# A change to a kernel

A Trainium2 kernel in raw Bass. Each change is traced through the code before it is run; then its result is given, and at the end why.

## The inputs

From the reference program:

~~~python
D_MODEL = 1024
BATCH = 1
SEQ = 512
DEPTH = 1
GRID_W = 64
CTX_LEN = 256
N_HEADS = 8
N_KV_HEADS = 2
HEAD_DIM = 64
WINDOW = 128
BLOCK = 128
ROPE_BASE = 10000.0
M_HEADS = 4
M_DIM = 128
CHUNK = 128
CONV_W = 3
ATT_WIDTH = N_HEADS * HEAD_DIM
KV_WIDTH = N_KV_HEADS * HEAD_DIM
M_WIDTH = M_HEADS * M_DIM
MIX_WIDTH = ATT_WIDTH + M_WIDTH
IN_SPLITS = (ATT_WIDTH, KV_WIDTH, KV_WIDTH, M_WIDTH, M_WIDTH, M_WIDTH, M_WIDTH, 4 * M_HEADS)
IN_COLS = sum(IN_SPLITS)
N_EXPERTS = 16
EXPERT_FF = 512
CAPACITY = 2
EPS = 1e-6
NEG = -1e30
f32 = jnp.float32
DEPTH_2 = 2
A_HEADS = 8
IDX_HEADS = 4
IDX_DIM = 64
TOPK_MAX = 256
B_HEADS = 4
B_VDIM = 2 * HEAD_DIM
D_A = A_HEADS * HEAD_DIM
D_B = B_HEADS * B_VDIM
FFN_HIDDEN = -(-8 * D_MODEL // (3 * 256)) * 256
ROPE_THETA = 10000.0
DENSE_Q_BLOCK = 128
SPARSE_Q_BLOCK = 32
POS_OFFSET_MAX = 4096
D_IN = sum(IN_WIDTHS)
_drawn_inputs = setup_inputs
def setup_inputs(seed=0):
    out = dict(first_inputs(seed))
    for name, value in second_inputs(seed + 1).items():
        if name != "x":
            out[name + "_2"] = value
    return out
def setup_inputs(seed=0):
    import zlib
    import numpy as np
    out = dict(_drawn_inputs(seed))
    spreads = {}
    factors = {'norm1_w': 6.505,
     'norm2_w': 5.445,
     'q_norm_w': 8.0,
     'k_norm_w': 8.0,
     'sink': 8.0,
     'mlstm_norm_w': 5.97,
     'a_q_norm_2': 8.0,
     'a_k_norm_2': 8.0,
     'idx_k_norm_2': 5.566,
     'b_q_norm_2': 5.604,
     'b_k_norm_2': 6.222,
     'b_subln_2': 12.657,
     'ffn_norm_2': 2.829}
    for name, (base, spread) in spreads.items():
        noise = np.random.default_rng([zlib.crc32(name.encode()), seed]).standard_normal(out[name].shape)
        drawn = base * np.exp(spread * noise) if base else spread * noise
        out[name] = __import__('jax').numpy.asarray(drawn.astype(out[name].dtype))
    for name, factor in factors.items():
        out[name] = (out[name] * factor).astype(out[name].dtype)
    return out
~~~

## The kernel

This version passes the check below. Parts that the changes do not touch are left out, as marked.

~~~python
import numpy as np
import concourse.bass as bass
from concourse import mybir
from contextlib import ExitStack
F32 = mybir.dt.float32
F32R = mybir.dt.float32r
I32 = mybir.dt.int32
ALU = mybir.AluOpType
ACT = mybir.ActivationFunctionType
X = mybir.AxisListType.X
NEG = -1e30
EPS = 1e-6
CST = {}
def constants():
    parts = []
    def put(name, a):
        full = np.zeros((128, a.shape[1]), np.float32)
        full[:a.shape[0]] = a
        CST[name] = (sum(p.shape[1] for p in parts), a.shape[1])
        parts.append(full)
# ... lines 21 to 23 left out
    put("ones", np.ones((128, 128), np.float32))
    put("strict", (i[:, None] < i[None]).astype(np.float32))
    put("iota", np.tile(np.arange(64, dtype=np.float32), (128, 1)))
    z = np.zeros((128, 128), np.float32)
# ... lines 28 to 34 stand in the diff
    ang = np.concatenate([(tok // 64).astype(f)[:, None] * freqs, (tok % 64).astype(f)[:, None] * freqs], 1)
    cos, sin = np.cos(ang.astype(np.float64)).astype(f), np.sin(ang.astype(np.float64)).astype(f)
    c2 = np.concatenate([cos, cos], 1).reshape(4, 128, 64).transpose(1, 0, 2).reshape(128, 256)
# ... lines 38 to 43 stand in the diff
    put("token", i[:, None] + 128.0 * np.arange(4)[None])
    put("tokens", np.tile(np.arange(512, dtype=np.float32), (128, 1)))
    return np.concatenate(parts, 1).astype(f)
# ... lines 47 to 53 left out
class Signal:
    def __init__(self, sem):
        self.sem, self.n, self.at, self.counted = sem, 0, {}, False
    def up(self, ins, *events):
        self.n += 1
        ins.then_inc(self.sem, 1)
        for e in events:
            if self.counted:
                assert self.at[e] >= self.n, e
            else:
                self.at[e] = self.n
        return (self.sem, self.n)
    def __getitem__(self, event):
        return (self.sem, self.at[event] if self.counted else self.at.get(event, 0))
# ... lines 68 to 75 left out
class Queue:
    def __init__(self, e):
        self.e, self.met = e, {}
    def wait_ge(self, sem, value):
        if self.met.get(sem.name, 0) < value:
            self.e.wait_ge(sem, value)
            self.met[sem.name] = value
class Banks:
    def __init__(self, T, first=0, n=8, shared=None):
        self.T, self.i, self.first, self.n = T, 0, first, n
        self.held, self.emptied = (shared.held, shared.emptied) if shared else (set(), [[] for _ in range(8)])
    def one(self):
        b = self.i % self.n
        while self.first + b in self.held:
            b = (b + 1) % self.n
        self.i = b + 1
        self.held.add(self.first + b)
        return self.first + b
# ... lines 94 to 100 left out
    def clear(self, *banks):
        for b in banks:
            for signal, event in self.emptied[b]:
                self.T.wait_ge(*signal[event])
    def give(self, b, *events):
        self.held.discard(b)
        self.emptied[b] = events
# ... lines 108 to 110 left out
def body(nc, d, out, ctx):
    def sb(name, shape, dt=F32):
        return ctx.enter_context(nc.sbuf_tensor(name, shape, dt))
    def sem(name):
        return ctx.enter_context(nc.semaphore(name))
    PS = ctx.enter_context(nc.psum_tensor("PS", [128, 4096], F32))
    def ps(b, n=512, m=128):
        return PS[0:m, 512 * b:512 * b + n]
    kept = CST["tokens"][0]
    cx = -(-nc.sbuf_base // 32) * 32
# ... lines 121 to 124 left out
    ident = C("ident")
    XT = sb("XT", [128, 8, 512])
# ... lines 127 to 131 left out
    hx = nc.sbuf_base
    sb("halves", [128, 8192])
# ... lines 134 to 139 stand in the diff
    XROWS = nc.dram_tensor("rows_dram", (512, 1024), F32, kind="Internal").ap()
    VT = sb("VT", [128, 256])
# ... lines 142 to 149 left out
    NRAW, NHL, NRX = 4, 3, 7
# ... lines 151 to 155 left out
        return nc.alloc_sbuf_tensor_at(name, [128, n], dt, offset=base + 4 * at)
# ... lines 157 to 159 left out
    FM, RX, RT = mem("FM", 0, 10752), mem("RX", 10752, 6144), mem("RT", 16896, 4096, F32R)
# ... lines 161 to 165 left out
    FF = mem("FF", 6144, 3072)
    W4 = [mem(n, at, 1024, F32R)[:, :] for n, at in (("W4H", 27648), ("W4L", 28672))]
    BUILD = mem("BUILD", 27648, 2048)[:, :].rearrange("p (o n) -> p o n", o=8)
# ... lines 169 to 171 left out
        return nc.alloc_sbuf_tensor_at(name, [128, n], dt, offset=hx + 4 * at)[:, :]
    T3, T2, T4 = (over_halves(n, at, 1024) for n, at in (("T3", 0), ("T2", 1024), ("T4", 2048)))
    XRAW = [over_halves(f"XRAW{j}", 3072 + 1024 * j, 1024) for j in range(4)]
    AF = [[mem(n, at, 2048, F32R)[:, :], more] for n, at, more in
          (("AFH", 9216, mem("AFH2", 29696, 1024, F32R)[:, :]), ("AFL", 11264, over_halves("AFL2", 7168, 1024, F32R)))]
# ... lines 177 to 182 stand in the diff
    LAST = [mem(f"LAST{m}", 20992 + 648 * m if m < 3 else 20240, 648)[:, :] for m in range(4)]
    def in_(t, o, n):
        return t[:, o:o + n]
    class Piece:
        after, gain, twos, needs, freed = None, None, False, None, None
    seq = []
# ... lines 189 to 191 left out
    nslot, nhalf, ring_of_halves = [0], [0], [NHL]
    loads = [0] * (NRAW + NRX)
    def take_half(user):
        h = min(range(ring_of_halves[0]), key=lambda x: half_last[x])
# ... lines 196 to 201 stand in the diff
        for k0 in range(0, w.shape[0] // 128, per):
            q = Piece()
            q.i, q.kc = len(seq), min(per, w.shape[0] // 128 - k0)
# ... lines 205 to 222 left out
            if split:
                m = 1024 if pad else m
                if own:
                    hi, lo = own
                else:
                    hi, lo = (x[:, 0:m] for x in take_half(q))
# ... lines 229 to 237 left out
    J = {}
# ... lines 239 to 252 left out
    rest = lambda j: [[plan(d["w_mod"][0][128 * k:128 * k + 128, 1024 * g:1024 * g + 1024], 1, 1024, False)[0]
# ... lines 254 to 270 left out
    class Place:
        def __init__(self, at, after, until, slot=None, since=0):
            self.at, self.after, self.since, self.until, self.slot, self.last = at, after, since, until, slot, None
    ring = [Place(None, None, 192, (nslot[0] + j) % (NRAW + NRX)) for j in range(NRAW + NRX)]
# ... lines 275 to 283 stand in the diff
    made = [0]
    def expert_piece(w, per, n):
        j = made[0]
        made[0] += 1
        place = min((x for x in PLACES if x.since <= j < x.until), key=lambda x: x.last)
        first, place.last = place.slot is None, j
        i = plan(w, per, n, False, True, at=place.at, place=place.slot)[0]
# ... lines 291 to 300 stand in the diff
        if g:
            J["dn", g - 1] = [both(d["w_down"], g - 1, 128 * k, 1) for k in range(4)]
# ... lines 303 to 305 left out
    PLAIN, GROUPS = 2, 11
# ... lines 307 to 382 left out
    wsem = [sem(f"raw{i}") for i in range(len(loads))]
    s_vr, s_c, s_rb, s_bg, s_x, s_cx, s_out = (sem("s_" + n) for n in ("vr", "c", "rb", "bg", "x", "cx", "out"))
# ... lines 385 to 387 left out
    lo = Either(lo_v, lo_p)
    prod, turned = signal("prod"), signal("turned")
    scored, weighed = signal("scored"), signal("weighed")
    summed = signal("summed")
    copy_v, copy_a = signal("copy_v"), signal("copy_a")
    copied = Either(copy_v, copy_a)
# ... lines 394 to 411 left out
    glu_v, glu_a = signal("glu_v"), signal("glu_a")
    total_v, total_p = signal("total_v"), signal("total_p")
    total_made = Either(total_v, total_p)
    built_n, built_s, built_hi, built_lo = signal("built_n"), signal("built_s"), signal("built_hi"), signal("built_lo")
# ... lines 416 to 418 left out
    for a, names in ((0, (("bmod", d["b_mod"].rearrange("a (k p) -> (a k) p", p=128)),
# ... lines 420 to 433 left out
            r0 = o
# ... lines 435 to 445 stand in the diff
    for l in range(2):
# ... lines 447 to 451 left out
    def vc(name, k, n=1):
        o = VROWS[name]
        return VT[:, o + k:o + k + n]
# ... lines 455 to 462 left out
    RSTR = SM[:, 356:360]
# ... lines 464 to 531 left out
        key, t = ropes[r]
# ... lines 533 to 550 left out
        key, t = ropes[r]
# ... lines 552 to 563 left out
    def programs(T, V, A, G, Y):
        B = Banks(T)
        D = Banks(T, 3, 4, B)
        PB = places
# ... lines 568 to 593 left out
        def dve_lo(upto):
            while nxt["lo_v"] < min(upto, end["lo_v"]):
# ... lines 596 to 599 left out
                if q.pad:
                    V.wait_ge(*zero_p["lo", q.i])
# ... lines 602 to 624 left out
                    zero_p.up(G.e.tensor_copy(q.lo, zero), ("lo", q.i))
# ... lines 626 to 628 left out
        def take(i):
            q = seq[i]
            if q.split:
                T.wait_ge(*hi["w", i])
                T.wait_ge(*lo["w", i])
            else:
                T.wait_ge(wsem[q.slot], q.loaded)
            return q
# ... lines 637 to 640 left out
        def pe_rows(key, pieces, lhs, tiles, ncols, operand, emptied, after, between=lambda n: None):
# ... lines 642 to 749 left out
        def act_rope_rows(r, src):
# ... lines 751 to 755 left out
            else:
                A.wait_ge(*rstd["rows", key[1]])
# ... lines 758 to 771 left out
        def pool_rope(r):
            nh, n0, groups, q, dst = rope(r)
            m2 = row_of(r)[:, 1, 0:64 * nh]
# ... lines 775 to 784 left out
        def dve_rope(r):
# ... lines 786 to 788 left out
            q3, s3 = (x.rearrange("p (h e) -> p h e", e=64) for x in (q, s))
# ... lines 790 to 799 left out
        def dve_rope_end(r):
            key, at = ropes[r]
            nh, n0, groups, q, dst = rope(r)
            s, m2 = row_of(r)[:, 0, 0:64 * nh], row_of(r)[:, 1, 0:64 * nh]
# ... lines 804 to 823 left out
                row_v.up(V.e.tensor_copy(o[:, :, 1, :], o[:, :, 0, :]), (r, "rows"))
# ... lines 825 to 827 left out
                row_v.up(V.e.tensor_copy(o[:, 320:384], o[:, 256:320]), (r, "rows"))
        def pe_rope_turns(upto):
            while nxt_turn["pe"] < upto:
                r = nxt_turn["pe"]
                nxt_turn["pe"] += 1
                T.wait_ge(*row_v[r, "rows"])
# ... lines 834 to 877 left out
        def sync_tokens():
            Y.e.dma_start(xr, d["x"][0].rearrange("(t p) f -> p t f", p=128)).then_inc(s_x, 16)
            Y.e.dma_start(cr, d["ctx"][0].rearrange("(t p) f -> p t f", p=128)).then_inc(s_cx, 16)
        def sync_setup():
            for o, i in rload:
                Y.e.dma_start(o, i).then_inc(s_rb, 16)
# ... lines 884 to 914 left out
            set_v.up(V.e.tensor_scalar(NSINK, R("sink"), -1.0, None, ALU.mult), "sink")
# ... lines 916 to 1019 left out
        def pe_mod_piece(pr, k, b):
            qs = [take(i) for i in J["mod"][pr][k]]
# ... lines 1022 to 1292 left out
                row_p.up(G.e.tensor_tensor(MO[:, t, :], MO[:, t, :], R("mn"), ALU.mult), ("mo", t))
# ... lines 1294 to 1372 left out
        def act_block_split(name, dst, gain=None):
            A.wait_ge(*turned["blk", name])
            split_a.up(A.e.activation(dst, ps(PB["blk", name]).rearrange("p (g n) -> p g n", g=4), ACT.Copy,
                                      scale=1.0 if gain is None else gain), name)
# ... lines 1377 to 1398 left out
        def pe_between1():
            rest = pe_mod_rest()
# ... lines 1401 to 1597 left out
        def rows(dr, ap, a=0, n=1):
# ... lines 1599 to 1608 left out
        def dve_gates():
            def step(ins, *events):
# ... lines 1611 to 1695 left out
        def pe_cells():
# ... lines 1697 to 1729 left out
            for h in range(4):
# ... lines 1731 to 1737 left out
                T.wait_ge(*gate_v["rows"])
# ... lines 1739 to 1749 left out
            T.wait_ge(*copy_v["ones"])
# ... lines 1751 to 1879 left out
        def dve_cells():
            def step(ins, *events):
                V.wait_ge(*cell_v.up(ins, *events))
# ... lines 1883 to 1887 left out
            V.wait_ge(*copy_a["mo", 3])
# ... lines 1889 to 2017 left out
        def dve_add_cols(key, columns, gate, nm=None, SQ=None):
# ... lines 2019 to 2029 left out
        def act_add_cols(key, columns, SQ, stat, nm=None):
# ... lines 2031 to 2041 left out
        def pe_add_cols(key, columns, rhs, operand, SQ, stat, also=lambda m: None):
            def after(m):
# ... lines 2044 to 2055 left out
            mm = mm3(ps(PB["router"]), (q.hi[:, k, :], q.lo[:, k, :]), raw_halves(k), k == 0, k == 7)
# ... lines 2057 to 2066 left out
                mm = T.e.matmul(ps(b, 16), SHIFT["x2"](k).to_broadcast([128, 128]), q.raw[:, k, :], start=(k == 0), stop=(k == 7))
# ... lines 2068 to 2100 left out
        XG = in_(FM, 0, 2048).rearrange("p (r k s) -> p r k s", r=2, k=8)
        GX = in_(FM, 2048, 1024)
        OHT = RT[:, 0:2048].rearrange("p (g n) -> p g n", g=4)
        OH = mem("OH", 28160, 1024, F32R)[:, :].rearrange("p (t s) -> p t s", t=4)
# ... lines 2105 to 2135 left out
        def act_token_rows():
            A.wait_ge(*rstd["rows", "x2"])
            for t in range(4):
                for f in range(2):
                    A.wait_ge(*turned["token rows", t, f])
                    done = copy_a.up(A.e.activation(XTOK[t][:, 512 * f:512 * f + 512], ps(PB["token rows", t, f]), ACT.Copy,
                                                    scale=RSTR[:, t:t + 1]), ("token rows", t, f))
                A.wait_ge(*done)
                A.e.dma_start(XROWS[128 * t:128 * t + 128, :], XTOK[t]).then_inc(s_rows, 16)
        def pool_gathered(g):
            G.wait_ge(*moe_v["index", g // 2])
            G.wait_ge(*turned["xg", g - 1, 1])
            G.e.indirect_dma_start(GX, None, XROWS[:, :],
                                   bass.IndirectOffsetOnAxis(ap=IDX[:, g:g + 1], axis=0)).then_inc(s_slots, 16)
        def pe_picked(h):
            T.wait_ge(*moe_v["oh", 0, 0])
            b = B.one()
            B.clear(b)
            for j in range(4):
                o = 512 * h + 256 * (j // 2) + j % 2
                for t in range(4):
                    T.wait_ge(*copy_a["token rows", t, h])
                    mm = T.e.matmul(ps(b)[:, 128 * j:128 * j + 128], XTOK[t][:, o:o - j % 2 + 256:2],
# ... lines 2159 to 2165 stand in the diff
                b = B.one()
                B.clear(b)
                for j in range(4):
                    o = 512 * h + 256 * (j // 2)
                    mm = T.e.transpose(ps(b)[:, 128 * j:128 * j + 128], GX[:, o + j % 2:o + 256:2], ident)
                PB["xg", g, h] = b
# ... lines 2172 to 2177 stand in the diff
            for a, src in enumerate((AC[:, 2, :], mod[:, 3, :, 0])):
                for h in range(2):
                    for k in range(2):
                        mm = T.e.matmul(PS[64 * h:64 * h + 64, 512 * b + 8 * a + k:512 * b + 8 * a + 8:2], ident[:, k:128:2],
                                        src[:, h:8:2], start=True, stop=True)
            PB["twos"] = b
            prod.up(mm, "twos")
            B.give(b, (moe_v, "twos"))
        def dve_twos():
            V.wait_ge(*prod["twos"])
# ... lines 2188 to 2193 stand in the diff
            for k in range(4):
# ... lines 2195 to 2200 stand in the diff
            for k in range(4, 8):
                copy_v.up(V.e.tensor_scalar(XG[:, g % 2, k, :], ps(PB["xg", g, 1])[:, 128 * k - 512:128 * k - 384],
                                            TWOS[:, 0, k:k + 1], TWOS[:, 1, k:k + 1], ALU.mult, ALU.add), *([("xg", g, 1)] if k == 7 else []))
# ... lines 2204 to 2220 left out
            moe_v.up(V.e.tensor_copy(AFX[:, :, :, 4:6], C("token").unsqueeze(2).unsqueeze(3).to_broadcast([128, 4, 8, 2])),
                     "affinities")
# ... lines 2223 to 2240 left out
                V.wait_ge(*prod[("moe", part_of[g - 4]), 7])
            moe_v.up(V.e.tensor_scalar(OHT[:, g % 4, :], TOKENS[:, :], OF[:, g:g + 1], None, ALU.is_equal), ("oht", g))
# ... lines 2243 to 2262 stand in the diff
            T.wait_ge(*moe_v["act", g])
            b = B.one()
# ... lines 2265 to 2282 left out
        def pe_down(g, amid=lambda k: None):
# ... lines 2284 to 2287 left out
            for k, pieces in enumerate(J["dn", g]):
                amid(k)
                qs = [take(p) for p in pieces]
# ... lines 2291 to 2317 left out
        def pe_moe():
# ... lines 2319 to 2331 left out
            for t in range(4):
                mm = T.e.transpose(PS[0:16, 512 * b + 128 * t:512 * b + 128 * t + 128], AFF[:, t, :], ident)
# ... lines 2334 to 2341 stand in the diff
            for q in range(4):
                mm = T.e.transpose(ps(b)[:, 16 * q:16 * q + 16], A16[1][:, 128 * q:128 * q + 128], ident[0:16, 0:16])
# ... lines 2344 to 2352 left out
                                MK[:, r, :].unsqueeze(1).to_broadcast([128, 3 - r, 16]), start=False, stop=(r == 2))
            PB["slot"] = b
# ... lines 2355 to 2361 stand in the diff
                    pe_gathered(s + 1)
                if s == 7:
# ... lines 2364 to 2397 left out
        def act_moe():
            end["hi"] = J["idx", 0][0]
            A.wait_ge(*prod["router"])
            moe_a.up(A.e.activation(LT, ps(PB["router"], 512, 16), ACT.Copy), "logits")
# ... lines 2402 to 2405 left out
            for s in range(9):
                if s < 8:
                    A.wait_ge(*prod["gu", s, 0])
# ... lines 2409 to 2412 left out
                    moe_a.up(A.e.activation(AG[:, s % 2, :], ps(PB["gu", s][0]), ACT.Silu), ("silu", s))
# ... lines 2414 to 2442 left out
        def dve_moe():
            def step(ins, *events):
                V.wait_ge(*moe_v.up(ins, *events))
            end["lo_v"] = J["idx", 0][0]
            V.wait_ge(*turned["rows", "x2"])
            V.wait_ge(*rstd.up(V.e.reciprocal(RSTR, ps(PB["rows", "x2"], 4)), ("rows", "x2")))
            V.wait_ge(*prod["router bias"])
# ... lines 2450 to 2474 left out
            def onehot(x, j):
                for q in range(4):
                    ins = V.e.tensor_tensor(
# ... lines 2478 to 2490 left out
            for s in range(9):
                if s == 7:
                    dve_back(back_at[7])
                if s < 8:
                    V.wait_ge(*moe_a["silu", s])
                    V.wait_ge(*prod["gu", s, 1])
                    moe_v.up(V.e.tensor_tensor(AG[:, s % 2, :], AG[:, s % 2, :], ps(PB["gu", s][1]), ALU.mult), ("act", s))
# ... lines 2498 to 2565 left out
                        idx_v.up(V.e.tensor_tensor(score, score, C("cmask", 512 - n, 512), ALU.add), ("scores", l, i))
# ... lines 2567 to 2580 left out
        def dve_rstd_rows(l):
            V.wait_ge(*turned["rows", l])
            rstd.up(V.e.reciprocal(RSTR, ps(PB["rows", l], 4)), ("rows", l))
# ... lines 2584 to 2626 left out
        def act_rows2(l):
# ... lines 2628 to 2643 left out
            for n in ("bq", "bk", "bv"):
                key = (n, l)
                r0_ = rope_no.get((key, 0))
                for m, i in enumerate(J[key]):
                    act_hi(i + 3)
                    if m == 3:
                        for t in range(4):
# ... lines 2651 to 2661 left out
                            else:
                                copy_a.up(A.e.activation(row_value(key, t), ps(PB[key, t]), ACT.Copy,
                                                         scale=RSTR[:, t:t + 1]), (key, t))
# ... lines 2665 to 2669 left out
        def dve_rows2(l):
# ... lines 2671 to 2676 left out
            for t in range(4):
                p = ps(PB[("idx", l), t], 324)
                V.wait_ge(*prod[("idx", l), t])
                V.wait_ge(*rstd["rows", l])
# ... lines 2681 to 2706 left out
        def pool_rows2(l):
# ... lines 2708 to 2713 left out
            idx_p.up(G.e.tensor_copy(mask_of(0), C("cmask", 384, 512)), ("mask", l, 0))
            for n in ("bq", "bk", "bv"):
                key = (n, l)
                r0_ = rope_no.get((key, 0))
                for m, i in enumerate(J[key]):
                    if n == "bq" and m == 2:
                        G.wait_ge(*row_v[first + 3, "rows"])
# ... lines 2721 to 2829 left out
        def act_between(l):
            first = rope_no[("aq", l), 0]
            for y in range(UPB0 + 20):
# ... lines 2833 to 2851 left out
                if at:
# ... lines 2853 to 2855 left out
                    mix_a.up(A.e.activation(tile, tile, ACT.Tanh, scale=0.5,
                                            bias=vc("gb", 16 * l + 8 * (g % 2) + 2 * (g // 2) + j)), ("g", l, g, j))
# ... lines 2858 to 3203 left out
        SQ5 = in_(FF, 0, 1024).rearrange("p (i n) -> p i n", i=2)
# ... lines 3205 to 3208 left out
        def in_twos(x):
            return x.rearrange("p (j n) -> p j n", j=2)
# ... lines 3211 to 3264 left out
        def pe_forms(l, c):
            for s in range(7):
# ... lines 3267 to 3270 left out
                T.wait_ge(*lo[q.name])
                T.wait_ge(*built_hi[l, 3])
                T.wait_ge(*built_lo[l, 3])
# ... lines 3274 to 3281 left out
        def pe_ffn_out(l, f):
            key, (c0, c1) = ("ffo", l, f), PARTS[f]
            for x, pieces in enumerate(J["ffo", l, f]):
                bs = [B.one() for _ in range(4)]
                for n, i in enumerate(pieces):
                    q = take(i)
                    for j in range(4):
# ... lines 3289 to 3291 left out
                        for k in range(2):
                            at = c0 + 2 * n + k
                            if f:
                                for half in range(2):
                                    T.wait_ge(*glu_a["hi", l, at // 2, half])
                                    T.wait_ge(*glu_v["lo", l, at // 2, half])
                            else:
                                T.wait_ge(*glu_a["hi", l, at])
                                T.wait_ge(*glu_v["lo", l, at])
# ... lines 3301 to 3310 left out
        def act_built(l, k):
            A.wait_ge(*built_s[l, k])
            A.wait_ge(*built_n[l, k])
            built_hi.up(A.e.activation(SIDE[0][:, 0, k, :], BUILD[:, 0, :], ACT.Copy))
            built_hi.up(A.e.activation(SIDE[0][:, 1:7, k, :], BUILD[:, 2:8, :], ACT.Copy), (l, k))
        def dve_built(l, k):
            if k:
                V.wait_ge(*built_lo[l, k - 1])
                V.wait_ge(*built_s[l, k - 1])
# ... lines 3320 to 3343 stand in the diff
                A.wait_ge(wsem[q.raw.slot], q.raw.loaded)
            else:
                A.wait_ge(*total_made[l, c, s])
            if isinstance(q.half_before, Built):
                A.wait_ge(*built_lo[l, 3])
# ... lines 3349 to 3359 left out
        def pool_third(l, c):
            up_b, up_a = raw_of(G, l, c, "up_b"), raw_of(G, l, c, "up_a")
            if c > PLAIN:
                G.wait_ge(*lo["form", l, c - 1, T_3])
                G.wait_ge(*total_p[l, c - 1, T_2])
                if 2 * c == PARTS[ffn_part(2 * c)][0]:
# ... lines 3366 to 3372 stand in the diff
            V.wait_ge(*total_p[l, c, T_3])
            total_v.up(V.e.tensor_tensor(up_a, up_a, gate_a, ALU.subtract), (l, c, T_1))
        def pool_second(l, c):
            gate_a = raw_of(G, l, c, "gate_a")
            G.wait_ge(*total_p[l, c, T_3])
            if c > PLAIN:
                G.wait_ge(*lo["form", l, c - 1, T_2])
                G.wait_ge(*total_p[l, c - 1, T_4])
            total_p.up(G.e.tensor_tensor(T2, T3, gate_a, ALU.add), (l, c, T_2))
        def pool_fourth(l, c):
            gate_b = raw_of(G, l, c, "gate_b")
            G.wait_ge(*total_p[l, c, T_2])
            if c > PLAIN:
                G.wait_ge(*lo["form", l, c - 1, T_4])
            total_p.up(G.e.tensor_tensor(T4, gate_b, T2, ALU.subtract), (l, c, T_4))
        def act_first(l, c):
            A.wait_ge(*prod["form", l, c, GATE_A])
            A.wait_ge(*glu_v["c11", l, c - 1] if c > PLAIN else glu_v["act", l, 2 * PLAIN - 1])
            glu_a.up(A.e.activation(U1, ps(PB["form", l, c, GATE_A]), ACT.Copy), ("first", l, c))
        def dve_u(l, c):
            V.wait_ge(*prod["form", l, c, T_2])
            V.wait_ge(*glu_a["first", l, c])
            V.wait_ge(*glu_v["act", l, c - 1, 0] if c > PLAIN else glu_a["silu", l, 2 * PLAIN - 2])
            t = glu_v.up(V.e.tensor_tensor(U2, U1, ps(PB["form", l, c, T_2]), ALU.add), ("u2", l, c))
            V.wait_ge(*t)
            V.wait_ge(*glu_v["c21", l, c - 1] if c > PLAIN else glu_v["act", l, 2 * PLAIN - 1])
            glu_v.up(V.e.tensor_tensor(U3, U2, ps(PB["form", l, c, T_3]), ALU.add), ("u3", l, c))
        def dve_c22(l, c):
            V.wait_ge(*prod["form", l, c, T_1])
            V.wait_ge(*glu_v["u3", l, c])
            V.wait_ge(*glu_v["act", l, c - 1, 1] if c > PLAIN else glu_a["silu", l, 2 * PLAIN - 1])
# ... lines 3404 to 3406 left out
        def dve_c11(l, c):
            V.wait_ge(*prod["form", l, c, GATE_B])
            V.wait_ge(*glu_v["lo", l, c - 1, 0] if c > PLAIN else glu_v["lo", l, 2 * PLAIN - 2])
            glu_v.up(V.e.tensor_tensor(SLU2[0], U1, ps(PB["form", l, c, GATE_B]), ALU.add), ("c11", l, c))
        def act_silu_a(l, c):
            A.wait_ge(*glu_v["c11", l, c])
            glu_a.up(A.e.activation(SLU2[0], SLU2[0], ACT.Silu), ("silu", l, c, 0))
        def dve_c21(l, c):
            V.wait_ge(*prod["form", l, c, T_4])
            V.wait_ge(*glu_v["lo", l, c - 1, 1] if c > PLAIN else glu_v["lo", l, 2 * PLAIN - 1])
            glu_v.up(V.e.tensor_tensor(SLU2[1], U3, ps(PB["form", l, c, T_4]), ALU.add), ("c21", l, c))
        def act_silu_b(l, c):
            A.wait_ge(*glu_v["c21", l, c])
            glu_a.up(A.e.activation(SLU2[1], SLU2[1], ACT.Silu), ("silu", l, c, 1))
        def dve_act_b(l, c):
            V.wait_ge(*glu_a["silu", l, c, 1])
            V.wait_ge(*glu_v["c22", l, c])
            glu_v.up(V.e.tensor_tensor(SLU2[1], SLU2[1], C22, ALU.mult), ("act", l, c, 1))
        def dve_act_a(l, c):
            V.wait_ge(*prod["form", l, c, UP_B])
            V.wait_ge(*glu_v["u4", l, c])
# ... lines 3428 to 3431 left out
        def act_hidden(l, c):
            f = ffn_part(2 * c)
            A.wait_ge(*prod[("ffo", l, f - 1), 7])
            for half in (1, 0):
                A.wait_ge(*glu_v["act", l, c, half])
                glu_a.up(A.e.activation(hidden_pair(0, c, half), in_twos(SLU2[half]), ACT.Copy), ("hi", l, c, half))
        def dve_hidden(l, c):
            for half in (1, 0):
                V.wait_ge(*glu_a["hi", l, c, half])
                glu_v.up(V.e.tensor_tensor(hidden_pair(1, c, half), in_twos(SLU2[half]),
                                           hidden_pair(0, c, half).bitcast(F32), ALU.subtract), ("lo", l, c, half))
        def act_ffn(l):
            for c, both in enumerate(J["ffi", l]):
# ... lines 3445 to 3459 stand in the diff
                    glu_a.up(A.e.activation(hidden_tile(0, m), SLU[:, j, :], ACT.Copy), ("hi", l, m))
            units = ffn_units(l)
            due = 2
            for n in range(len(units)):
# ... lines 3464 to 3469 left out
                while due <= min(upto, len(units) - 1):
# ... lines 3471 to 3474 left out
                        act_hi(out_piece(l, x, y) + 1)
# ... lines 3476 to 3483 stand in the diff
                    act_hidden(l, c)
# ... lines 3485 to 3488 left out
        def act_sums(l, x):
            key = ("ffo", l, LAST_PART)
            for m in range(4 * x, 4 * x + 4):
                A.wait_ge(*added[key, m])
                act_gained(("an", 1), m)
                act_square_added(key, m, SQ5)
        def dve_ffn(l):
            dve_rstd(("out2", l), 512, RST)
            V.wait_ge(*rstd["out2", l])
# ... lines 3498 to 3509 stand in the diff
                                V.wait_ge(*prod["fi", l, m, 0])
                                if m >= 2:
                                    V.wait_ge(*glu_a["silu", l, m - 2])
                                glu_v.up(V.e.tensor_tensor(GTE[:, j, :], ps(PB["fi", l, m, 0]), RST[:, :], ALU.mult),
                                         ("gate", l, m))
                for j in range(2):
                    m = 2 * c + j
# ... lines 3517 to 3529 stand in the diff
                what, c, s = unit_at(units, n - 1)
# ... lines 3531 to 3541 left out
                while due <= min(n + 2, len(units) - 1):
# ... lines 3543 to 3545 left out
                    elif y not in (T_1, GATE_B):
                        low_of_form(V, lo_v, l, x, y)
                    if (kind, y) == ("form", GATE_A):
                        dve_first(l, x)
# ... lines 3550 to 3560 stand in the diff
                    dve_hidden(l, c)
# ... lines 3562 to 3564 left out
        def dve_ffn_added(l, f, x):
            key, stat = ("ffo", l, f), f == LAST_PART and l == 0
            for m in range(4 * x, 4 * x + 4):
                if stat and m >= 2:
                    dve_square_added(key, m - 1, SQ5)
                dve_add(key, m, None)
                if stat and m:
                    dve_gained(("an", 1), m - 1)
# ... lines 3573 to 3580 stand in the diff
                    what, c, s = unit_at(units, n + ahead)
# ... lines 3582 to 3663 left out
        def sync_engine():
            wide = False
            sync_tokens()
            for q in seq:
                if q.i == J["mv"][0]:
                    sync_setup()
                if q.needs is not None:
                    Y.wait_ge(*prod["w", q.needs])
                if q.before:
                    p = q.before
                    if p.freed:
                        for s, event in p.freed():
                            Y.wait_ge(*s[event])
                    elif p.split:
                        Y.wait_ge(*hi["w", p.i])
                        Y.wait_ge(*lo["w", p.i])
                        if p.gain:
                            Y.wait_ge(*prod["router bias"])
                    else:
                        Y.wait_ge(*prod["w", p.i])
                elif q.after == "rows":
                    Y.wait_ge(*prod["mb", 1, 3])
                elif q.after == "out":
# ... lines 3687 to 3692 stand in the diff
                    Y.wait_ge(*prod[("moe", 2), 7])
                elif NRAW <= q.slot < NRAW + NRX and not wide:
                    Y.wait_ge(*prod["w", J["out"][1][0]])
                    wide = True
                    Y.e.dma_start(TOKENS[:, :], d["cst"][:, kept:]).then_inc(s_tokens, 16)
                if q.twos:
                    Y.e.dma_start(q.flat, q.src.rearrange("(p k) n -> p (k n)", k=2)).then_inc(wsem[q.slot], 16)
                else:
                    Y.e.dma_start(q.raw, q.src.rearrange("(k p) n -> p k n", p=128)).then_inc(wsem[q.slot], 16)
            n = 0
            for t in range(4):
                for f in range(2):
                    Y.wait_ge(*copied["or", t, f])
# ... lines 3706 to 3708 left out
            Y.wait_ge(s_out, n)
# ... lines 3710 to 3739 left out
~~~

## The check

Each version is built for the chip and then run in the instruction-level simulator with its race detector on. The run must end, and the outputs must be finite and agree with the reference within bounds. A version can fail by a data race, a semaphore race, a deadlock, NaN or inf, wrong values, a read of memory that it has not written, or a refusal by the build. The simulator fills memory that was never written with NaN and refuses most reads of bytes that still belong to an earlier tile. The race detector takes semaphore waits and drains, with what follows from them, as order. Queue order serves between TensorE's matmuls and transposes, except in the row-tile case below; on another engine it does not order a compute instruction's write after an earlier compute instruction's read, whatever the distance. It also counts as data races, when nothing orders them, two engines on one PSUM bank and 32-partition quadrant, reads included; two matmuls from different row tiles of one tiling mode into one bank and quadrant; and two Pool instructions in which different Q7 cores both read or both write the same 16 partitions, the cores being counted from each operand's start partition. A wait on an engine's compute instruction covers its earlier compute instructions. Most reads of SBUF or PSUM bytes last written under another tensor's name are refused, padding included.

## Change 1, to the kernel above

~~~diff
--- before.py
+++ after.py
@@ -28,7 +28,6 @@
     m0 = np.where(i[None] >= i[:, None], 0, NEG)
     m2 = np.where(i[None] <= i[:, None], 0, NEG)
     put("lmask", np.concatenate([z, z, m0, z, m2], 1))
-    put("cmask", np.concatenate([z, z, z, m2], 1))
     f = np.float32
     freqs = np.power(10000.0, -(np.arange(16, dtype=f) / f(16)).astype(np.float64)).astype(f)
     tok = np.arange(512)
@@ -38,6 +37,7 @@
     s2 = np.concatenate([-sin, sin], 1).reshape(4, 128, 64).transpose(1, 0, 2).reshape(128, 256)
     put("cos1", c2)
     put("sin1", s2)
+    put("cmask", np.concatenate([z, z, z, m2], 1))
     p = np.power(10000.0, (np.arange(0, 64, 2, dtype=f) / f(64)).astype(np.float64)).astype(f)
     put("invf", np.tile(f(1) / p, (128, 1)))
     put("eps", np.full((128, 1), EPS, f))
@@ -134,6 +134,7 @@
     OPH = nc.alloc_sbuf_tensor_at("OPH", [128, 8, 512], F32R, offset=hx)
     OPL = nc.alloc_sbuf_tensor_at("OPL", [128, 8, 512], F32R, offset=hx + 16384)
     XP = nc.alloc_sbuf_tensor_at("XP", [128, 8, 1024], F32, offset=hx)
+    rx = nc.sbuf_base
     RST = sb("RST", [128, 512])
     RB = sb("RB", [128, 1288])
     IDX = sb("IDX", [128, 8], mybir.dt.uint32)
@@ -177,6 +178,8 @@
     AF = [[(a[:, 0:1024], a[:, 1024:2048], b)[x].rearrange("p (j n) -> p j n", j=2) for x in range(3)] for a, b in AF]
     ORM = mem("ORM", 6144, 4096)
     TOKENS = mem("TOKENS", 30208, 512)
+    OLD_MASKS = nc.alloc_sbuf_tensor_at("OLD_MASKS", [128, 1024], F32, offset=cx + 4 * CST["lmask"][0])[:, :]
+    OLD_ROOTS = nc.alloc_sbuf_tensor_at("OLD_ROOTS", [128, 1024], F32, offset=rx)[:, :]
     XTOK = [mem(f"XTOK{t}", at, 1024)[:, :] for t, at in enumerate((1024, 2048, 8704, 9728))]
     ONCE = mem("ONCE", 16896, 12288)
     H3 = mem("H3", 18944, 1296, F32R)
@@ -196,6 +199,7 @@
         user.half_before, half_of[h] = half_of[h], user
         nhalf[0] += 1
         half_last[h] = nhalf[0]
+        user.half = h
         return HALVES[h]
     def plan(w, per, ncols, split, wide=False, pad=None, own=None, pool=False, at=None, place=None):
         first = len(seq)
@@ -275,9 +279,12 @@
     PLACES = [Place(XP[:, x, :], "rows", n) for x, n in ((2, 88), (3, 112), (6, 88), (7, 112))]
     PLACES += ring
     PLACES += [Place(once(j), None, n) for j, n in ((4, 128), (5, 128), (6, 152), (7, 152), (10, 192))]
-    PLACES += [Place(in_(FM, 3072 + 1024 * j, 1024), "out", n) for j, n in enumerate((184, 184, 184, 192, 192))]
+    user = {h: max(i for i in J["out"][1] if seq[i].half == h) for h in range(NHL)}
+    PLACES += [Place(in_(FM, 3072 + 1024 * h, 1024), user[h], 184) for h in sorted(user, key=user.get)]
+    PLACES += [Place(in_(FM, 6144 + 1024 * j, 1024), "out", 192) for j in range(2)]
     PLACES += [Place(XP[:, x, :], "router", n) for x, n in ((0, 40), (1, 64), (4, 40), (5, 64))]
     PLACES += [Place(once(j), "router", n) for j, n in ((0, 80), (1, 80), (2, 176), (3, 176), (8, 176), (9, 176))]
+    PLACES += [Place(OLD_MASKS, "router", 192), Place(OLD_ROOTS, "roots", 192)]
     PLACES += [Place(once(11), "slots", 192, since=56)]
     for j, place in enumerate(PLACES):
         place.last = j - len(PLACES)
@@ -291,10 +298,13 @@
         if first:
             place.slot, seq[i].after = seq[i].slot, place.after
         return i
+    def gate_up_steps(g):
+        return [(j, n) for ns in (((0, 1), (2, 3)) if g == 0 else ((0, 1, 2, 3),)) for j in range(2) for n in ns]
     both = lambda w, g, k0, per: [expert_piece(w[0, 2 * g + i, k0:k0 + 128 * per, :], per, w.shape[3]) for i in range(2)]
     for g in range(9):
         if g < 8:
-            J["gu", g] = [[both(w, g, 256 * n, 2) for n in range(4)] for w in (d["w_gate"], d["w_up"])]
+            part = {(j, n): both((d["w_gate"], d["w_up"])[j], g, 256 * n, 2) for j, n in gate_up_steps(g)}
+            J["gu", g] = [[part[j, n] for n in range(4)] for j in range(2)]
             for pieces in J["gu", g][0] + J["gu", g][1]:
                 for i in pieces:
                     seq[i].twos = True
@@ -435,11 +445,11 @@
         else:
             r1 = o
     RBAT, rload, o = {}, [], 0
-    for name, ap, n in ([("qn", d["q_norm_w"][0], 64), ("kn", d["k_norm_w"][0], 64)] +
+    for name, ap, n in ([("mn", d["mlstm_norm_w"][0], 512), ("qn", d["q_norm_w"][0], 64), ("kn", d["k_norm_w"][0], 64)] +
                         [(f"{m}{l}", d[k][l], n) for l in range(2) for m, k, n in
                          (("aq", "a_q_norm_2", 64), ("ak", "a_k_norm_2", 64), ("ik", "idx_k_norm_2", 64),
                           ("bq", "b_q_norm_2", 64), ("bk", "b_k_norm_2", 64))] +
-                        [("mn", d["mlstm_norm_w"][0], 512), ("sink", d["sink"][0], 8)]):
+                        [("sink", d["sink"][0], 8)]):
         rload.append((RB[:, o:o + n], ap.partition_broadcast(128)))
         RBAT[name] = (o, n)
         o += n
@@ -2159,7 +2169,7 @@
                                     OH[:, t, 0:128].bitcast(F32), start=(t == 0), stop=(t == 3))
             PB["xg", 0, h] = b
             turned.up(mm, ("xg", 0, h))
-            B.give(b, (copied, ("xg", 0, h)))
+            B.give(b, (copied, ("xg", 0, h)), (copy_a, ("xg", 0, h, "rest")))
         def pe_gathered(g):
             T.wait_ge(s_slots, 16 * g)
             for h in range(2):
@@ -2172,6 +2182,13 @@
                 turned.up(mm, ("xg", g, h))
                 B.give(b, (copied, ("xg", g, h)))
         TWOS = in_(FM, 8680, 16).rearrange("p (a k) -> p a k", a=2)
+        def pe_clock_kept():
+            b = B.one()
+            B.clear(b)
+            for m in range(7):
+                mm = T.e.matmul(ps(b), ident, XT[:, m, :], start=True, stop=True)
+            prod.up(mm, "clock")
+            B.give(b, (prod, "clock"))
         def pe_twos():
             b = B.one()
             B.clear(b)
@@ -2188,6 +2205,14 @@
             moe_v.up(V.e.tensor_copy(in_(FM, 8680, 16), ps(PB["twos"], 16)), "twos")
         def act_gathered(g):
             A.wait_ge(*moe_v["twos"])
+            if g == 0:
+                for h in range(2):
+                    A.wait_ge(*turned["xg", 0, h])
+                    for k in (4 * h + 2, 4 * h + 3):
+                        ins = A.e.activation(XG[:, 0, k, :], ps(PB["xg", 0, h])[:, 128 * (k % 4):128 * (k % 4) + 128], ACT.Identity,
+                                             bias=TWOS[:, 1, k:k + 1], scale=TWOS[:, 0, k:k + 1])
+                        copy_a.up(ins, *([("xg", 0, h, "rest")] if k % 4 == 3 else []))
+                return
             A.wait_ge(*turned["xg", g, 0])
             if g >= 2:
                 A.wait_ge(*prod["gu", g - 2, 1])
@@ -2195,6 +2220,14 @@
                 copy_a.up(A.e.activation(XG[:, g % 2, k, :], ps(PB["xg", g, 0])[:, 128 * k:128 * k + 128], ACT.Identity,
                                          bias=TWOS[:, 1, k:k + 1], scale=TWOS[:, 0, k:k + 1]), *([("xg", g, 0)] if k == 3 else []))
         def dve_gathered(g):
+            if g == 0:
+                for h in range(2):
+                    V.wait_ge(*turned["xg", 0, h])
+                    for k in (4 * h, 4 * h + 1):
+                        ins = V.e.tensor_scalar(XG[:, 0, k, :], ps(PB["xg", 0, h])[:, 128 * (k % 4):128 * (k % 4) + 128],
+                                                TWOS[:, 0, k:k + 1], TWOS[:, 1, k:k + 1], ALU.mult, ALU.add)
+                        copy_v.up(ins, *([("xg", 0, h)] if k % 4 == 1 else []))
+                return
             V.wait_ge(*turned["xg", g, 1])
             if g >= 2:
                 V.wait_ge(*prod["gu", g - 2, 1])
@@ -2243,20 +2276,21 @@
         def pe_gate_up(g, amid=lambda x: None):
             PB["gu", g] = (B.one(), B.one())
             B.clear(*PB["gu", g])
-            for j in range(2):
-                b = PB["gu", g][j]
-                for n, pieces in enumerate(J["gu", g][j]):
-                    if (g, j, n) == (0, 0, 2):
-                        pe_picked(1)
-                    if j == 0 and n in (0, 2):
-                        T.wait_ge(*copied["xg", g, n // 2])
-                    qs = [take(p) for p in pieces]
-                    for k in range(2):
-                        for i, q in enumerate(qs):
-                            mm = T.e.matmul(PS[64 * i:64 * i + 64, 512 * b:512 * b + 512], XG[:, g % 2, 2 * n + k, 64 * i:64 * i + 64],
-                                            q.raw[:, k, :], start=(n == 0 and k == 0), stop=(n == 3 and k == 1))
-                    prod.up(mm, *[("w", p) for p in pieces], *([("gu", g, j)] if n == 3 else []))
-                    amid(4 * j + n)
+            for step, (j, n) in enumerate(gate_up_steps(g)):
+                b, pieces = PB["gu", g][j], J["gu", g][j][n]
+                if g == 0 and (j, n) == (0, 2):
+                    pe_picked(1)
+                if j == 0 and n in (0, 2):
+                    T.wait_ge(*copied["xg", g, n // 2])
+                    if g == 0:
+                        T.wait_ge(*copy_a["xg", 0, n // 2, "rest"])
+                qs = [take(p) for p in pieces]
+                for k in range(2):
+                    for i, q in enumerate(qs):
+                        mm = T.e.matmul(PS[64 * i:64 * i + 64, 512 * b:512 * b + 512], XG[:, g % 2, 2 * n + k, 64 * i:64 * i + 64],
+                                        q.raw[:, k, :], start=(n == 0 and k == 0), stop=(n == 3 and k == 1))
+                prod.up(mm, *[("w", p) for p in pieces], *([("gu", g, j)] if n == 3 else []))
+                amid(step)
             B.give(PB["gu", g][0], (moe_a, ("silu", g)))
             B.give(PB["gu", g][1], (moe_v, ("act", g)))
         def pe_act_turned(g):
@@ -2334,8 +2368,9 @@
             PB["aff"] = b
             turned.up(mm, "aff")
             B.give(b, (moe_v, "aff16"))
+            pe_twos()
             pe_token_rows()
-            pe_twos()
+            pe_clock_kept()
             T.wait_ge(*moe_v["mask"])
             b = B.one()
             B.clear(b)
@@ -2355,7 +2390,7 @@
             prod.up(mm, "slot")
             B.give(b, (moe_v, "slot"))
             pe_picked(0)
-            slots_at = {(0, 3): 0, (0, 6): 1, (1, 0): 2, (1, 4): 3}
+            slots_at = {(0, 4): 0, (0, 7): 1, (1, 0): 2, (1, 4): 3}
             for s in range(9):
                 if s < 7:
                     pe_gate_up(s, lambda x: pe_slots(slots_at[s, x]) if (s, x) in slots_at else None)
@@ -3320,24 +3355,21 @@
                 V.wait_ge(*built_hi[l, k - 1])
             for x in range(2):
                 m = 4 * x + k
-                built_n.up(V.e.scalar_tensor_tensor(BUILD[:, 2 * x:2 * x + 2, :], in_twos(XT[:, m, :]), vc("fn", 8 * l + m),
-                                                    in_twos(RST[:, :]), ALU.mult, ALU.mult), (l, k))
+                t = built_n.up(V.e.scalar_tensor_tensor(BUILD[:, 2 * x:2 * x + 2, :], in_twos(XT[:, m, :]), vc("fn", 8 * l + m),
+                                                        in_twos(RST[:, :]), ALU.mult, ALU.mult), (l, k))
+            a11, a21, a12, a22, s1, s2, s3, s4 = (BUILD[:, x, :] for x in range(8))
+            V.wait_ge(*t)
+            t = built_s.up(V.e.tensor_tensor(s1, a21, a22, ALU.add))
+            built_s.up(V.e.tensor_tensor(s3, a11, a21, ALU.subtract))
+            V.wait_ge(*t)
+            t = built_s.up(V.e.tensor_tensor(s2, s1, a11, ALU.subtract))
+            V.wait_ge(*t)
+            built_s.up(V.e.tensor_tensor(s4, a12, s2, ALU.subtract), (l, k))
         def dve_built_low(l, k):
             V.wait_ge(*built_hi[l, k])
             built_lo.up(V.e.tensor_tensor(SIDE[1][:, 0, k, :], BUILD[:, 0, :], SIDE[0][:, 0, k, :].bitcast(F32), ALU.subtract))
             built_lo.up(V.e.tensor_tensor(SIDE[1][:, 1:7, k, :], BUILD[:, 2:8, :], SIDE[0][:, 1:7, k, :].bitcast(F32),
                                           ALU.subtract), (l, k))
-        def pool_built(l, k):
-            a11, a21, a12, a22, s1, s2, s3, s4 = (BUILD[:, x, :] for x in range(8))
-            G.wait_ge(*built_n[l, k])
-            if k:
-                G.wait_ge(*built_lo[l, k - 1])
-            t = built_s.up(G.e.tensor_tensor(s1, a21, a22, ALU.add))
-            built_s.up(G.e.tensor_tensor(s3, a11, a21, ALU.subtract))
-            G.wait_ge(*t)
-            t = built_s.up(G.e.tensor_tensor(s2, s1, a11, ALU.subtract))
-            G.wait_ge(*t)
-            built_s.up(G.e.tensor_tensor(s4, a12, s2, ALU.subtract), (l, k))
         def act_form(l, c, s):
             q = J["form", l, c, s]
             if q.raw:
@@ -3366,7 +3398,7 @@
                     G.wait_ge(*glu_v["lo", l, c - 1, 0])
             else:
                 G.wait_ge(*prod["w", J["ffi", l][-1][1][1]])
-                G.wait_ge(*glu_v["lo", l, 2 * PLAIN - 1])
+                G.wait_ge(*built_lo[l, 3])
             total_p.up(G.e.tensor_tensor(T3, up_b, up_a, ALU.subtract), (l, c, T_3))
         def dve_first(l, c):
             up_a, gate_a = raw_of(V, l, c, "up_a"), raw_of(V, l, c, "gate_a")
@@ -3445,15 +3477,15 @@
                 for x, pieces in enumerate(both):
                     for n, i in enumerate(pieces):
                         act_hi(i + 3)
-                        u = 4 * c + 2 * x + n
-                        if u in (2, 4, 6):
-                            act_built(l, u // 2 - 1)
+                        if (x, n) == (1, 0):
+                            act_built(l, 2 * c)
                 for j in range(2):
                     m = 2 * c + j
                     A.wait_ge(*glu_v["gate", l, m])
                     if m >= 2:
                         A.wait_ge(*glu_v["lo", l, m - 2])
                     glu_a.up(A.e.activation(SLU[:, j, :], GTE[:, j, :], ACT.Silu), ("silu", l, m))
+                act_built(l, 2 * c + 1)
                 for j in range(2):
                     m = 2 * c + j
                     A.wait_ge(*glu_v["act", l, m])
@@ -3476,8 +3508,6 @@
                     due += 1
                 if n >= len(units) - 2:
                     act_hi(out_piece(l, LAST_PART, PARTS[-1][1] - PARTS[-1][0] - 1) + 2 + n - (len(units) - 2))
-                if n == 1:
-                    act_built(l, 3)
                 if (what, s) == ("form", T_4):
                     act_silu_b(l, c)
                 if (what, s) == ("form", UP_B):
@@ -3498,12 +3528,19 @@
             for c, both in enumerate(J["ffi", l]):
                 for x, pieces in enumerate(both):
                     for n, i in enumerate(pieces):
+                        if (c, x, n) == (1, 1, 1):
+                            dve_built_low(l, 2)
                         dve_lo(i + 3)
-                        u = 4 * c + 2 * x + n
-                        if u in (3, 5):
-                            dve_built_low(l, (u - 3) // 2)
-                        if u in (1, 3, 5):
-                            dve_built(l, u // 2)
+                        if (c, x, n) == (0, 0, 1):
+                            dve_built(l, 0)
+                        elif (c, x, n) == (0, 1, 1):
+                            dve_built_low(l, 0)
+                            dve_built(l, 1)
+                        elif (c, x, n) == (1, 0, 0):
+                            dve_built_low(l, 1)
+                            dve_built(l, 2)
+                        elif (c, x, n) == (1, 1, 1):
+                            dve_built(l, 3)
                         if (x, n) == (1, 0):
                             for j in range(2):
                                 m = 2 * c + j
@@ -3517,13 +3554,18 @@
                     V.wait_ge(*prod["fi", l, m, 1])
                     if m >= 2:
                         V.wait_ge(*glu_v["act", l, m - 2])
-                    t = glu_v.up(V.e.tensor_tensor(SQ5[:, j, :], ps(PB["fi", l, m, 1]), RST[:, :], ALU.mult), ("up", l, m))
-                    V.wait_ge(*t)
+                    glu_v.up(V.e.tensor_tensor(SQ5[:, j, :], ps(PB["fi", l, m, 1]), RST[:, :], ALU.mult), ("up", l, m))
+                for j in range(2):
+                    m = 2 * c + j
+                    V.wait_ge(*glu_v["up", l, m])
                     V.wait_ge(*glu_a["silu", l, m])
                     glu_v.up(V.e.tensor_tensor(SLU[:, j, :], SLU[:, j, :], SQ5[:, j, :], ALU.mult), ("act", l, m))
+                for j in range(2):
+                    m = 2 * c + j
                     V.wait_ge(*glu_a["hi", l, m])
                     glu_v.up(V.e.tensor_tensor(hidden_tile(1, m), SLU[:, j, :], hidden_tile(0, m).bitcast(F32),
                                                ALU.subtract), ("lo", l, m))
+            dve_built_low(l, 3)
             units = ffn_units(l)
             due = 2
             for n in range(len(units)):
@@ -3550,11 +3592,6 @@
                     due += 1
                 if n >= len(units) - 2:
                     dve_lo(out_piece(l, LAST_PART, PARTS[-1][1] - PARTS[-1][0] - 1) + 2 + n - (len(units) - 2))
-                if n == 0:
-                    dve_built_low(l, 2)
-                    dve_built(l, 3)
-                elif n == 2:
-                    dve_built_low(l, 3)
                 if what == "form" and s == T_4:
                     dve_act_b(l, c)
                 if what == "form" and s == UP_B:
@@ -3573,8 +3610,6 @@
             if stat and x:
                 dve_gained(("an", 1), 7)
         def pool_ffn(l):
-            for k in range(4):
-                pool_built(l, k)
             units = ffn_units(l)
             for n in range(len(units)):
                 for ahead in (0, 2, 3, 4):
@@ -3687,6 +3722,10 @@
                     Y.wait_ge(*prod["out", 7])
                 elif q.after == "router":
                     Y.wait_ge(*prod["router"])
+                elif q.after == "roots":
+                    Y.wait_ge(*turned["rows", "x2"])
+                elif isinstance(q.after, int):
+                    Y.wait_ge(*prod["w", q.after])
                 elif q.after == "slots":
                     Y.wait_ge(*prod["slots", 3])
                 elif q.after == "back":
~~~

### Trace

1. The hunks, in order.
- `cmask` moves after `sin1`; `lmask`, `cos1`, `sin1` now lie together from `CST["lmask"][0]`.
- `rx` records the address of `RST`.
- `OLD_MASKS` and `OLD_ROOTS`, [128, 1024] F32 each, alias the constants and `RST`/`RB`.
- `user.half = h` is recorded.
- `PLACES`: three `FM` places follow their last `J["out"][1]` user; two new places, after "router" and "roots".
- `gate_up_steps`: for g = 0 the order is (0,0),(0,1),(1,0),(1,1),(0,2),(0,3),(1,2),(1,3).
- `mn` moves to the front of `RB`.
- `pe_picked` gives its bank against two events, `copied` and `copy_a[..., "rest"]`.
- `pe_clock_kept`: seven matmuls into a free bank, signal `prod["clock"]`.
- `act_gathered(0)` and `dve_gathered(0)` share each bank `PB["xg", 0, h]`.
- `pe_gate_up` follows the new step order and waits for "rest".
- `pe_twos` precedes `pe_token_rows`; `slots_at` becomes (0,4), (0,7).
- The sums of `pool_built` move into `dve_built` on VectorE.
- `pool_third` waits on `built_lo[l, 3]`.
- `act_built`, `dve_built`, `dve_built_low` calls move; the up/act/lo loop splits in three.
- `sync_engine` gains waits for "roots" and integer `after`.

2. `OLD_MASKS`. `lmask` is five blocks of 128 = 640 columns, then `cos1` 256 (640 to 895) and `sin1` 256 (896 to 1151). Does the 1024-column alias reach `cmask`, which is read later by `C("cmask", 384, 512)` in `pool_rows2`? It ends at column 1023, inside `sin1`; `cmask` starts at 1152. The load waits `prod["router"]`. The last readers of `lmask`, `cos1` and `sin1` are left out.

3. `OLD_ROOTS`. `RST` is 512 columns, so the alias covers `RST` and columns 0 to 511 of `RB`. After the reorder those are exactly `mn`; `qn` starts at 512, and the total 512 + 128 + 640 + 8 = 1288 agrees with `sb("RB", [128, 1288])`. The second-part norms and `sink` stay outside the alias. The load waits `turned["rows", "x2"]`. `RST` is written again by `dve_rstd(("out2", l), 512, RST)` before `dve_built` reads it; other users of `RST` and any alignment between `RST` and `RB` are left out.

4. `FM` places. `Y.wait_ge(*prod["w", q.after])` with `q.after = user[h]` orders the load after the matmuls that last read half h. Where `HALVES[h]` lies is left out, so the match with `3072 + 1024 * h` cannot be traced.

5. `pe_clock_kept` and `pe_twos`. In `pe_clock_kept` each matmul is [128,128] F32 by [128,512] into one whole bank with `start=True, stop=True`; `B.clear(b)` precedes it, and the next taker waits `prod["clock"]`. `XT` is only read here. The lines by which `pe_twos` learns that `AC` and `mod` are written are left out.

6. The split evacuation for g = 0, h = 0. `pe_picked(0)` fills bank b = `PB["xg", 0, 0]` over partitions 0 to 127 and signals `turned.up(mm, ("xg", 0, h))`.
- VectorE: `V.wait_ge(*turned["xg", 0, h])`, then k = 0, 1 read `ps(b)[:, 0:128]` and `[:, 128:256]`.
- ScalarE: `A.wait_ge(*moe_v["twos"])`, `A.wait_ge(*turned["xg", 0, h])`, then k = 2, 3 read `[:, 256:384]` and `[:, 384:512]`.
`ps(b)` is `PS[0:128, 512*b:512*b+512]`, so both engines read the same bank on all four quadrants. Does any wait order one reader after the other? In `act_gathered` the only VectorE event is `moe_v["twos"]`, raised by the copy in `dve_twos`. `dve_gathered` reads `TWOS`, which that copy writes, so the event comes before VectorE's reads of bank b and covers none of them. In `dve_gathered(0)` the only wait is on `turned`; `copy_a[..., "rest"]` is awaited by TensorE alone, in `pe_gate_up` and `B.clear`. The Trainium skill, PSUM — Partial Sum Buffer, states that a ScalarE read and a VectorE read of one bank and quadrant collide even at disjoint columns, and the check counts that pair as a data race. Before the change, ScalarE read bank `("xg", g, 0)` and VectorE bank `("xg", g, 1)`, never the same one.

7. Could earlier waits of the callers order the pair? The call sites are left out. For h = 1 the printed loops decide without them: between ScalarE's h = 0 reads and its h = 1 reads stands only `A.wait_ge(*turned["xg", 0, 1])`, and the same holds for VectorE. Both are released by one TensorE event, from `pe_picked(1)` at step (0,2), and that event precedes both sets of reads of that bank. No chain can run from VectorE's k = 4, 5 to ScalarE's k = 6, 7 or back. The conflict is unordered on every schedule.

8. Is that point reachable? Step 0 waits `copied["xg", 0, 0]` (VectorE, k = 1) and "rest" (ScalarE, k = 3); both need only `turned["xg", 0, 0]`, raised before the loop. Steps 0 to 3 use `XG` chunks 2n + k = 0 to 3. Step 4 is (0,2): `pe_picked(1)` runs, then TensorE waits for the h = 1 copies. Weight pieces are planned in the same `gate_up_steps` order as they are taken. `pe_slots(0)` and `pe_slots(1)` come at steps 4 and 7, after the h = 1 copies are released. No cycle forms on these lines. The accumulation groups of j = 0 and of j = 1 use separate banks, with `start` at n = 0, k = 0 for each j.

9. The FFN reorder, met later. `dve_built(l, k)` waits `built_lo`, `built_s`, `built_hi` of k − 1 before it rewrites `BUILD`, and `V.wait_ge(*t)` separates each write from its read. VectorE order: built 0, low 0, built 1, low 1, built 2, low 2, built 3, low 3. ScalarE order: `act_built` 0 at (c 0, x 1, n 0), 1 after the silu pair, 2 at (1,1,0), 3 after the second pair. `dve_built_low(l, 1)` at (1,0,0) needs `act_built(l, 1)`, which needs built 1 from (0,1,1), already issued. `act_built(l, 3)` needs built 3 at (1,1,1), which needs `built_hi[l, 2]`, raised earlier on ScalarE; the gates for m = 2, 3 were issued at (1,1,0). The chain advances. `pool_third` now waits `built_lo[l, 3]`, issued on VectorE after `("lo", l, 3)`, so it covers the wait it replaces. In the split loop, `glu_v["up", l, m]` precedes each "act" multiply.

10. Weighing. The overlays of steps 2 to 4 match their sizes on the printed lines, though some readers are left out; a fault there is only possible. The FFN changes close and come later. The shared reads of `PB["xg", 0, h]` by ScalarE and VectorE have no order on any schedule and are met at the start of the expert loop. The run is expected to stop there with a PSUM bank conflict reported as a data race.

Verdict before the run: it fails with a data race (chance of passing: 4 in 100).

### Result

The version failed with a data race.

~~~text
PsumBankConflict: PSUM bank conflict (core 0): Activation READ(PS) and the earlier DVE READ(PS) both use PSUM bank 7, partitions 0-31, and nothing orders them: the earlier instruction is DVE instruction #588 and engine Activation is only synchronized with DVE instructions through #582.
Prior Instruction I-14354 : DVE TensorScalarPtr out=[dt.float32@FM_57_set+128:[[10752, 128], [1, 128]]] in=[dt.float32@PS_set+3712:[[4096, 128], [1, 128]], dt.float32@FM_57_set+8681:[[10752, 128], [1, 1]], dt.float32@FM_57_set+8689:[[10752, 128], [1, 1]]] op0=AluOpType.mult reverse0=False op1=AluOpType.add reverse1=False apply_transpose=False is_tensor_scalar_addr=False is_scalar_tensor_tensor=False is_tensor_tensor_scan=False negate_second_output=False  update:S[copy_v]++1
Current Instruction I-18777 : ACT Activation wait:S[turned]>=94 out=[dt.float32@FM_57_set+256:[[10752, 128], [1, 128]]] in=[dt.float32@PS_set+3840:[[4096, 128], [1, 128]], dt.float32@FM_57_set+8690:[[10752, 128], [1, 1]], dt.float32@FM_57_set+8682:[[10752, 128], [1, 1]], 0] func=ActivationFunctionType.Identity  update:S[copy_a]++1
~~~

## Trying a fix

Step 6 found it: `PS+3712` is bank 7, column 128, VectorE's k = 1 (#588); `PS+3840` is column 256, ScalarE's k = 2. ScalarE knows VectorE only through #582. ScalarE must wait for `copy_v["xg", 0, h]`, for both h.

~~~diff
--- before.py
+++ after.py
@@ -2209,4 +2209,5 @@
                 for h in range(2):
                     A.wait_ge(*turned["xg", 0, h])
+                    A.wait_ge(*copy_v["xg", 0, h])
                     for k in (4 * h + 2, 4 * h + 3):
                         ins = A.e.activation(XG[:, 0, k, :], ps(PB["xg", 0, h])[:, 128 * (k % 4):128 * (k % 4) + 128], ACT.Identity,
~~~

The event stands on VectorE's second read of each bank and covers its first, so ScalarE's reads follow both. VectorE's copies wait only for `turned` there, and the second bank needs only finished first-bank copies, so no cycle shows on the printed lines. The call sites are left out. The larger risk is a hidden second fault in `OLD_MASKS`, `OLD_ROOTS`, the `FM` places or the feed-forward reorder; a pass is more likely than not. Chance of passing: 77 in 100.

The patched version passed the check.

The run confirms that ScalarE's reads of each shared bank now follow VectorE's, for both h; the patched version was not run on a chip. The patch cures the fault and keeps the split, but gives up the two engines' overlap within a bank. The forecast's "needs only finished first-bank copies" is false: `pe_picked(1)` also waits for `copy_a["token rows", t, h]`, and the steps before it take weight pieces.

## Why change 1 failed

The rule, two engines on one bank and quadrant with reads included, comes from the check and from the Trainium skill, PSUM — Partial Sum Buffer. Before the change the engines read separate banks, `PB["xg", g, 0]` and `PB["xg", g, 1]`. A chip would be harmed whenever the reads overlap: that skill page reports a collision error and mostly wrong data for the readers (not run).

The trace in hindsight. The trace's forecast was right, and step 6 decided it.

The message settles step 7's doubt about the left-out call sites for the h = 0 pair: no caller ordered it. The h = 1 conflict that step 7 argued was not reported; the patched version's wait stands inside the loop over h and orders those reads too.

Step 8 is false where it says that the h = 0 copies behind `copied` and "rest" need only `turned["xg", 0, 0]`: ScalarE's copies also wait for `moe_v["twos"]`, and each engine's earlier queued work comes first. The verdict did not turn on it.

Steps 2 to 5 rested on left-out readers and placements, steps 8 and 9 partly on left-out callers. The patched version keeps those overlays, the step order and the FFN reorder unchanged, so the simulator accepted them; the chip was not run.

To carry over. When the evacuation of a PSUM result is split between ScalarE and VectorE, compute the bank and partitions each engine reads: disjoint columns of one bank still conflict, so each engine needs its own bank or quadrant, or the two engines' accesses must be ordered, by a wait of one on the other or by a chain of waits. The same holds for any two of TensorE, ScalarE and VectorE, writes as well as reads.
